# A change to a kernel

A Trainium2 kernel in Tile for eight cores. Each change is traced through the code before it is run; then its result is given, and at the end why.

## The inputs

From the reference program:

~~~python
D_MODEL = 1024
BATCH = 1
SEQ = 256
DEPTH = 2
CHUNK = 64
N_MIXERS = 2
NORM_EPS = 1e-6
ATTN_HEADS = 16
ATTN_KV_HEADS = 4
ATTN_HEAD_DIM = 64
ATTN_GROUP = ATTN_HEADS // ATTN_KV_HEADS
ATTN_WINDOW = 128
WINDOW_CHUNKS = ATTN_WINDOW // CHUNK
ROPE_THETA = 10000.0
ATTN_IN_DIM = (ATTN_HEADS + 2 * ATTN_KV_HEADS) * ATTN_HEAD_DIM
HGRN_HEADS = 8
HGRN_KEY_DIM = D_MODEL // HGRN_HEADS
HGRN_VAL_DIM = D_MODEL // HGRN_HEADS
HGRN_IN_DIM = 4 * D_MODEL
PEER_HEADS = 8
PEER_N_KEYS = 128
PEER_N_EXPERTS = PEER_N_KEYS * PEER_N_KEYS
PEER_TOPK = 16
PEER_QUERY_DIM = 256
PEER_HALF = PEER_QUERY_DIM // 2
PEER_BLOCK = 128
N_ATTN_LAYERS = (DEPTH + N_MIXERS - 1) // N_MIXERS
N_HGRN_LAYERS = DEPTH // N_MIXERS
kernel_name = "hybrid_swa_hgrn2_peer_trunk"
_drawn_inputs = setup_float32
def setup_float32(seed: int = 0) -> dict:
    key = jax.random.key(0)
    ks = jax.random.split(key, 16)
    f32 = jnp.float32
    nrm = lambda k, shape, scale: jax.random.normal(k, shape, f32) * scale
    return {
        'x': nrm(ks[0], (BATCH, SEQ, D_MODEL), 1.0),
        'mixer_norm': 1.0 + nrm(ks[1], (DEPTH, D_MODEL), 0.01),
        'attn_w_in': nrm(ks[2], (N_ATTN_LAYERS, D_MODEL, ATTN_IN_DIM), D_MODEL ** -0.5),
        'attn_sinks': nrm(ks[3], (N_ATTN_LAYERS, ATTN_HEADS), 0.5),
        'attn_w_out': nrm(ks[4], (N_ATTN_LAYERS, ATTN_HEADS * ATTN_HEAD_DIM, D_MODEL), (ATTN_HEADS * ATTN_HEAD_DIM) ** -0.5),
        'hgrn_w_in': nrm(ks[5], (N_HGRN_LAYERS, D_MODEL, HGRN_IN_DIM), D_MODEL ** -0.5),
        'hgrn_lb_raw': nrm(ks[6], (N_HGRN_LAYERS, HGRN_HEADS * HGRN_KEY_DIM), 0.5),
        'hgrn_out_norm': 1.0 + nrm(ks[7], (N_HGRN_LAYERS, HGRN_VAL_DIM), 0.01),
        'hgrn_w_out': nrm(ks[8], (N_HGRN_LAYERS, D_MODEL, D_MODEL), D_MODEL ** -0.5),
        'ffn_norm': 1.0 + nrm(ks[9], (DEPTH, D_MODEL), 0.01),
        'peer_w_q': nrm(ks[10], (DEPTH, D_MODEL, PEER_HEADS * PEER_QUERY_DIM), D_MODEL ** -0.5),
        'peer_sub_keys': nrm(ks[11], (DEPTH, PEER_HEADS, 2, PEER_N_KEYS, PEER_HALF), PEER_HALF ** -0.5),
        'peer_u': nrm(ks[12], (DEPTH, PEER_N_EXPERTS, D_MODEL), D_MODEL ** -0.5),
        'peer_v': nrm(ks[13], (DEPTH, PEER_N_EXPERTS, D_MODEL), D_MODEL ** -0.5),
        'final_norm': 1.0 + nrm(ks[14], (D_MODEL,), 0.01),
    }
def setup_float32(seed=0):
    import zlib
    import numpy as np
    out = dict(_drawn_inputs(seed))
    spreads = {}
    factors = {'mixer_norm': 6.552,
     'attn_sinks': 8.0,
     'hgrn_out_norm': 42.442,
     'ffn_norm': 25.16,
     'peer_sub_keys': 2.669,
     'peer_u': 2.932,
     'final_norm': 33.047}
    for name, (base, spread) in spreads.items():
        noise = np.random.default_rng([zlib.crc32(name.encode()), seed]).standard_normal(out[name].shape)
        drawn = base * np.exp(spread * noise) if base else spread * noise
        out[name] = __import__('jax').numpy.asarray(drawn.astype(out[name].dtype))
    for name, factor in factors.items():
        out[name] = (out[name] * factor).astype(out[name].dtype)
    return out
def setup_inputs():
    return {k: jnp.asarray(v).astype(jnp.bfloat16) for k, v in setup_float32(0).items()}
~~~

## The kernel

This version passes the check below.

~~~python
import numpy as np
import ml_dtypes
from concourse import mybir
import concourse.bass as bass
BF = mybir.dt.bfloat16
F32 = mybir.dt.float32
U16 = mybir.dt.uint16
U32 = mybir.dt.uint32
AF = mybir.ActivationFunctionType
OP = mybir.AluOpType
AX = mybir.AxisListType
RG = [list(range(8))]
NEG = -1.0e30
LNEXP = "natural_log_exp_and_others"
GELU = "gelu_and_others"
def input_shard_spec():
    e = ("core_a", "core_b", "hbm")
    return {"peer_u": (None, e, None), "peer_v": (None, e, None)}
def _tables():
    p = np.arange(128)
    bf = ml_dtypes.bfloat16
    ident = np.eye(128)
    iota = np.broadcast_to(np.arange(128)[None, :], (128, 128))
    grid = np.broadcast_to(np.repeat(np.arange(16), 16)[None, :], (128, 256))
    stack = (p[:, None] % 32 == np.arange(32)[None, :]).astype(np.float64)
    blk = (p[:, None] // 32 == np.arange(4)[None, :]).astype(np.float64)
    ones = np.ones((128, 128))
    cb = np.concatenate([ident, iota, grid, stack, blk, ones], 1).astype(bf)
    pos = np.arange(256, dtype=np.float64)
    inv = 10000.0 ** (-np.arange(0, 64, 2, dtype=np.float64) / 64)
    ang = (pos.astype(np.float32)[:, None] * inv.astype(np.float32)[None, :]).astype(np.float64)
    cos = np.concatenate([np.cos(ang), np.cos(ang)], 1).reshape(2, 128, 64).transpose(1, 0, 2).reshape(128, 128)
    sin = np.concatenate([-np.sin(ang), np.sin(ang)], 1).reshape(2, 128, 64).transpose(1, 0, 2).reshape(128, 128)
    cf = np.concatenate([ident, cos, sin], 1).astype(np.float32)
    s = p[:, None]
    t = p[None, :]
    m = []
    for l in range(7):
        m.append(((s >> (l + 1)) == (t >> (l + 1))) & (((s >> l) & 1) == 0) & (((t >> l) & 1) == 1))
    m.append(s == t)
    cm = np.stack(m, 1).reshape(128, 8 * 128).astype(np.uint16)
    d = []
    for l in range(7):
        n = 1 << l
        same = (s >> (l + 1)) == (t >> (l + 1))
        first = ((t >> l) & 1) == 0
        mid = (t >> (l + 1) << (l + 1)) + n
        d.append(same & np.where(first, (s > t) & (s < mid), (s >= mid) & (s <= t)))
    cd = np.stack(d + [s > t, d[6], s <= t], 1).reshape(128, 10 * 128).astype(bf)
    return np.ascontiguousarray(cb), np.ascontiguousarray(cf), np.ascontiguousarray(cm), np.ascontiguousarray(cd)
def kernel(tc, ins, outs):
    nc = tc.nc
    out = outs[0]
    pid = nc.partition_id()
    V, S, G, T, Y = nc.vector, nc.scalar, nc.gpsimd, nc.tensor, nc.sync
    cbn, cfn, cmn, cdn = _tables()
    cb_d = nc.inline_tensor(cbn, name="tab_bf")
    cf_d = nc.inline_tensor(cfn, name="tab_f32")
    cm_d = nc.inline_tensor(cmn, name="tab_mask")
    cd_d = nc.inline_tensor(cdn, name="tab_span")
    def exchange(dst, src, **kw):
        with tc.collective(replica_groups=RG, shared_outs=[dst], sems=1) as cc:
            (recv,) = cc.sems
            n = cc.remote_dma_broadcast_einops(dst, src, remote_sem=recv, **kw)
            cc.wait_inc(recv, n, acquire=[dst])
    def a2a(dst, src):
        exchange(dst, src, rearrange="R p S f -> S p R f")
    def gather(dst, src):
        exchange(dst, src, repeat="R p f -> S p R f")
    from contextlib import ExitStack, nullcontext
    ENG = {mybir.EngineType.PE, mybir.EngineType.Activation, mybir.EngineType.DVE}
    es = ExitStack()
    pp = es.enter_context(tc.sbuf_pool(name="pp", bufs=1))
    ps = es.enter_context(tc.psum_pool(name="ps", bufs=6))
    pt = es.enter_context(tc.psum_pool(name="pt", bufs=2))
    def bank(shape, dt=F32):
        return ps.tile(shape, dt, name="bank", tag="bank")
    cb = pp.tile([128, 676], BF, name="cb")
    cf = pp.tile([128, 384], F32, name="cf")
    cm = pp.tile([128, 8, 128], U16, name="cm")
    cd = pp.tile([128, 10, 128], BF, name="cd")
    gr = pp.tile([41, 128], BF, name="gr")
    gT = pp.tile([128, 41], F32, name="gT")
    eps = pp.tile([128, 1], F32, name="eps")
    eul = pp.tile([128, 16], F32, name="eul")
    identb = cb[:, 0:128]
    iota = cb[:, 128:256]
    grid = cb[:, 256:512].rearrange("p (i k) -> p i k", i=16)
    stack = cb[:, 512:544]
    blk = cb[:, 544:548]
    onesb = cb[:, 548:676]
    identf = cf[:, 0:128]
    cosT = cf[:, 128:256].rearrange("p (j f) -> p j f", j=2)
    sinT = cf[:, 256:384].rearrange("p (j f) -> p j f", j=2)
    ms0 = ExitStack()
    ms0.enter_context(tc.manual_schedule(engines=ENG))
    zz = pp.tile([128, 512], BF, name="zz")
    V.memset(zz[:], 0.0)
    V.memset(eps[:], 1e-6)
    V.memset(eul[:], float(np.e))
    wo = pp.tile([128, 8, 1024], BF, name="wo0", tag="wo")
    wh = pp.tile([128, 8, 4, 128], BF, name="wh")
    h = pp.tile([128, 8, 32], F32, name="h")
    kT = pp.tile([128, 2, 2, 128], BF, name="kT")
    iotaT = pp.tile([128, 128, 8], BF, name="iotaT")
    ap_ = ExitStack()
    at = ap_.enter_context(tc.sbuf_pool(name="at", bufs=1))
    xn_ = at.tile([128, 2, 1024], BF, name="xnat")
    w = at.tile([128, 8, 256], BF, name="w")
    sk = at.tile([128, 2], BF, name="sk")
    xv = ins["x"][0].rearrange("(j p) d -> p j d", p=128)
    S.dma_start(out=xn_[:, 0], in_=xv[:, 0])
    S.dma_start(out=xn_[:, 1], in_=xv[:, 1])
    S.preload_act_table_set(LNEXP)
    Y.dma_start(out=cb[:], in_=cb_d[:])
    Y.dma_start(out=gr[0:16, :], in_=ins["mixer_norm"].rearrange("l (k p) -> (l k) p", p=128))
    Y.dma_start(out=gr[16:32, :], in_=ins["ffn_norm"].rearrange("l (k p) -> (l k) p", p=128))
    Y.dma_start(out=gr[32:40, :], in_=ins["final_norm"].rearrange("(k p) -> k p", p=128))
    Y.dma_start(out=gr[40:41, :], in_=ins["hgrn_out_norm"][:, :])
    wv_ = ins["attn_w_in"][0].rearrange("(k p) c -> p k c", p=128)
    kvh = pid // 2
    for k in (slice(0, 4), slice(4, 8)):
        Y.dma_start(out=w[:, k, 0:128], in_=wv_[:, k, bass.ds(pid * 128, 128)])
        Y.dma_start(out=w[:, k, 128:192], in_=wv_[:, k, bass.ds(kvh * 64 + 1024, 64)])
        Y.dma_start(out=w[:, k, 192:256], in_=wv_[:, k, bass.ds(kvh * 64 + 1280, 64)])
    Y.dma_start(out=cf[:], in_=cf_d[:])
    Y.dma_start(out=sk[:], in_=ins["attn_sinks"][0:1, bass.ds(pid * 2, 2)].partition_broadcast(128))
    G.tensor_copy(iotaT[:], iota.unsqueeze(2).broadcast_to([128, 128, 8]))
    def gate(dst, ev):
        S.copy(dst, ev)
    def load_wq(l, ev=None):
        t = pp.tile([128, 8, 256], BF, name=f"wq{l}", tag="wq")
        if ev is not None:
            gate(t[0:1, 0, 0:1], ev)
        Y.dma_start(out=t[:], in_=ins["peer_w_q"][l].rearrange("(k p) c -> p k c", p=128)[:, :, bass.ds(pid * 256, 256)])
        return t
    def load_keys(l, ev=None):
        kn = pp.tile([128, 2, 128], BF, name="kn", tag="kn")
        if ev is not None:
            gate(kn[0:1, 0, 0:1], ev)
        Y.dma_start(out=kn[:], in_=ins["peer_sub_keys"][l, bass.ds(pid, 1)].rearrange("h c k d -> k (h c) d"))
        return kn
    def turn_keys(l, kn):
        b = pt.tile([128, 2, 128], BF, name="tb", tag="tb")
        for i in range(2):
            T.transpose(b[:, i], kn[:, i], identb)
        V.tensor_copy(kT[:, l], b[:])
    def load_wo(dst, w_, ev=None):
        wv = w_.rearrange("(k p) c -> p k c", p=128)
        for k in range(0, 8, 2):
            if ev is not None:
                gate(dst[0:1, k, 0:1], ev)
            Y.dma_start(out=dst[:, k : k + 2], in_=wv[:, k : k + 2])
    uTs, raws = {}, {}
    def load_u(l, cs, ev=None, tag="raw", bufs=4):
        uv = ins["peer_u"][l].rearrange("(e p) d -> p e d", p=128)
        for c in cs:
            raw = raws[l, c] = pp.tile([128, 2, 1024], BF, name="raw", tag=tag, bufs=bufs)
            if ev is not None:
                gate(raw[0:1, 0, 0:1], ev)
            Y.dma_start(out=raw[:], in_=uv[:, 2 * c : 2 * c + 2])
    def turn_u(l, es, eng=None):
        if l not in uTs:
            uTs[l] = pp.tile([128, 16, 8, 128], BF, name=f"uT{l}", tag="uT")
        for e in es:
            b = pt.tile([128, 8, 128], BF, name="tb", tag="tb")
            for i in range(8):
                T.transpose(b[:, i], raws[l, e // 2][:, e % 2, i * 128 : (i + 1) * 128], identb)
            if (eng or ("S", "V")[e % 2]) == "S":
                S.copy(uTs[l][:, e], b[:])
            else:
                V.tensor_copy(uTs[l][:, e], b[:])
    vts = {0: {}, 1: {}}
    def load_v(l, cs, ev=None):
        vv = ins["peer_v"][l].rearrange("(e p) d -> p e d", p=128)
        for c in cs:
            t = pp.tile([128, 2, 1024], BF, name=f"vt{l}{c}", tag="vt", bufs=11)
            if ev is not None:
                gate(t[0:1, 0, 0:1], ev)
            Y.dma_start(out=t[:], in_=vv[:, 2 * c : 2 * c + 2])
            vts[l][c] = t
    load_u(0, range(2))
    kn0 = load_keys(0)
    wq0 = load_wq(0)
    load_u(0, range(2, 4))
    load_wo(wo, ins["attn_w_out"][0])
    warm = bank([128, 512])
    def spin(n):
        for _ in range(n):
            T.matmul(warm[:], zz[:, 0:128], zz[:], start=True, stop=True)
    spin(6)
    gb = pt.tile([128, 41], BF, name="tb", tag="tb")
    T.transpose(gb[:], gr[:], identb[0:41, 0:41])
    V.tensor_copy(gT[:], gb[:])
    g_mix = [gT[:, 0:8], gT[:, 8:16]]
    g_ffn = [gT[:, 16:24], gT[:, 24:32]]
    g_fin = gT[:, 32:40]
    g_hg = gT[:, 40:41]
    sq = at.tile([128, 1024], F32, name="sq")
    ssq = at.tile([128, 2], F32, name="ssq")
    rs = at.tile([128, 2], F32, name="rs")
    xh = at.tile([128, 8, 256], BF, name="xh")
    xl0 = at.tile([128, 8, 256], BF, name="xl0")
    xT = at.tile([128, 8, 256], BF, name="xT")
    xg = at.tile([128, 2, 256], F32, name="xg")
    xo = pp.tile([128, 8, 32], BF, name="xo")
    for a in range(2):
        b = pt.tile([128, 4, 256], BF, name="tb", tag="tb")
        for k in range(4):
            for j in range(2):
                T.transpose(b[:, k, j * 128 : (j + 1) * 128], xn_[:, j, (4 * a + k) * 128 : (4 * a + k + 1) * 128], identb)
        if a == 0:
            S.copy(xT[:, 0:4], b[:])
        else:
            V.tensor_copy(xT[:, 4:8], b[:])
    for k in range(4):
        S.activation(xh[:, k], xT[:, k], AF.Copy, scale=g_mix[0][:, k : k + 1])
    for k in range(2):
        G.tensor_scalar(xg[:, k], xT[:, k], g_mix[0][:, k : k + 1], None, OP.mult)
        G.tensor_tensor(xl0[:, k], xg[:, k], xh[:, k], OP.subtract)
    for k in range(4, 8):
        V.tensor_scalar(xh[:, k], xT[:, k], g_mix[0][:, k : k + 1], None, OP.mult)
    for k in (4, 5, 6, 7, 2, 3):
        V.scalar_tensor_tensor(xl0[:, k], xT[:, k], g_mix[0][:, k : k + 1], xh[:, k], OP.mult, OP.subtract)
    V.tensor_copy(xo[:], xT[:, :, bass.ds(pid * 32, 32)])
    for j in range(2):
        S.activation(sq[:], xn_[:, j], AF.Square, accum_out=ssq[:, j : j + 1])
    S.activation(rs[:], ssq[:], AF.Ln, scale=1.0 / 1024, bias=eps[:])
    S.activation(rs[:], rs[:], AF.Exp, scale=-0.5)
    spin(6)
    qkv = [bank([128, 256]) for _ in range(2)]
    for i, xx in enumerate((xh, xl0)):
        for j in range(2):
            for n, k in enumerate((0, 1, 2, 3, 4, 5, 6, 7) if i == 0 else (4, 5, 6, 7, 2, 3, 0, 1)):
                T.matmul(qkv[j][:], xx[:, k, j * 128 : (j + 1) * 128], w[:, k], start=(n == 0 and i == 0), stop=(n == 7 and i == 1))
    cosr = at.tile([128, 2, 64], F32, name="cosr")
    sinr = at.tile([128, 2, 64], F32, name="sinr")
    nsk = at.tile([128, 2], F32, name="nsk")
    for j in range(2):
        V.tensor_scalar(cosr[:, j], cosT[:, j], rs[:, j : j + 1], None, OP.mult)
        V.tensor_scalar(sinr[:, j], sinT[:, j], rs[:, j : j + 1], None, OP.mult)
    V.tensor_scalar(nsk[:], sk[:], -1.0, None, OP.mult)
    A = at.tile([128, 2, 3, 64], F32, name="A")
    B = at.tile([128, 2, 3, 64], F32, name="B")
    C = at.tile([128, 2, 4, 64], F32, name="C")
    vw = at.tile([128, 2, 2, 2, 64], BF, name="vw")
    G.memset(vw[64:128, :, 1, 0, :], 0.0)
    TQ = [bank([128, 2, 128]) for _ in range(2)]
    qh = at.tile([128, 2, 256], BF, name="qh")
    ql = at.tile([128, 2, 256], BF, name="ql")
    for j in range(2):
        qk3 = qkv[j][:, 0:192].rearrange("p (h f) -> p h f", h=3)
        V.tensor_tensor(A[:, j], qk3, cosr[:, j].unsqueeze(1).broadcast_to([128, 3, 64]), OP.mult)
        for o, i in ((0, 32), (32, 0)):
            V.tensor_tensor(B[:, j, :, o : o + 32], qk3[:, :, i : i + 32], sinr[:, j, o : o + 32].unsqueeze(1).broadcast_to([128, 3, 32]), OP.mult)
        S.activation(vw[:, 0, 0, j], qkv[j][:, 192:256], AF.Copy, scale=rs[:, j : j + 1])
        V.tensor_tensor(C[:, j, 0:3], A[:, j], B[:, j], OP.add)
        V.tensor_tensor(C[:, j, 3], A[:, j, 2], B[:, j, 2], OP.add)
    for j in range(2):
        V.scalar_tensor_tensor(vw[:, 1, 0, j], qkv[j][:, 192:256], rs[:, j : j + 1], vw[:, 0, 0, j], OP.mult, OP.subtract)
    for i in range(2):
        G.tensor_copy(vw[0:64, i, 1], vw[0:64, i, 0])
        G.tensor_copy(vw[64:128, i, 1, 1], vw[64:128, i, 0, 0])
    sc = [[bank([128, 128]) for _ in range(2)] for _ in range(2)]
    for hh in range(2):
        V.memset(sc[0][hh][0:64, 64:128], NEG)
    for j in range(2):
        for g in range(2):
            T.transpose(TQ[j][:, g], C[:, j, 2 * g : 2 * g + 2, :].rearrange("p h f -> p (h f)"), identf)
        jc = slice(j * 128, (j + 1) * 128)
        S.copy(qh[:, :, jc], TQ[j][:])
        V.tensor_tensor(ql[:, :, jc], TQ[j][:], qh[:, :, jc], OP.subtract)
    mx = at.tile([128, 2, 2], F32, name="mx")
    nm = at.tile([128, 2, 2], F32, name="nm")
    se = at.tile([128, 2, 2], F32, name="se")
    den = at.tile([128, 2, 2], F32, name="den")
    P = at.tile([128, 2, 2, 128], F32, name="P")
    Pn = at.tile([128, 2, 2, 128], F32, name="Pn")
    ph = at.tile([128, 2, 2, 128], BF, name="ph")
    pl = at.tile([128, 2, 2, 128], BF, name="pl")
    for j in range(2):
        for hh in range(2):
            r = slice(64 * hh, 64 * hh + 64)
            for c in (2 * j, 2 * j + 1):
                par = c % 2
                o = slice(64 * par, 64 * par + 64)
                cs = slice(c * 64, c * 64 + 64)
                if par:
                    pieces = [(slice(0, 128), slice((c - 1) * 64, (c + 1) * 64))]
                else:
                    pieces = [(slice(0, 64), cs)]
                    if c:
                        pieces.append((slice(64, 128), slice((c - 1) * 64, c * 64)))
                for oc, kc in pieces:
                    for i, (a, b) in enumerate(((qh, qh), (qh, ql), (ql, qh))):
                        T.matmul(sc[j][hh][o, oc], a[r, 0, cs], b[r, 1, kc], start=(i == 0), stop=(i == 2))
        for hh in range(2):
            V.tensor_reduce(mx[:, j, hh : hh + 1], sc[j][hh][:], AX.X, OP.max)
        V.scalar_tensor_tensor(nm[:, j], mx[:, j], -0.125, nsk[:], OP.mult, OP.min)
        V.tensor_tensor(se[:, j], nm[:, j], nsk[:], OP.subtract)
        for hh in range(2):
            S.activation(P[:, j, hh], sc[j][hh][:], AF.Exp, scale=0.125, bias=nm[:, j, hh : hh + 1], accum_out=den[:, j, hh : hh + 1])
        S.activation(se[:, j], se[:, j], AF.Exp)
    turn_u(0, [0], "S")
    PT = [bank([128, 2, 128]) for _ in range(2)]
    for j in range(2):
        V.tensor_tensor(den[:, j], den[:, j], se[:, j], OP.add)
        V.reciprocal(den[:, j], den[:, j])
        for hh in range(2):
            V.tensor_scalar(Pn[:, j, hh], P[:, j, hh], den[:, j, hh : hh + 1], None, OP.mult)
            T.transpose(PT[j][:, hh], Pn[:, j, hh], identf)
    for j in range(2):
        S.copy(ph[:, j], PT[j][:])
        V.tensor_tensor(pl[:, j], PT[j][:], ph[:, j], OP.subtract)
    oT = bank([128, 256])
    for c in range(4):
        for hh in range(2):
            j, par = c // 2, c % 2
            vv = vw[:, :, 1 - par, j]
            src = slice(64 * par, 64 * par + 64)
            for i, (a, b) in enumerate(((0, ph), (1, ph), (0, pl))):
                T.matmul(oT[64 * hh : 64 * hh + 64, c * 64 : c * 64 + 64], vv[:, a], b[:, j, hh, src], start=(i == 0), stop=(i == 2))
    osb = at.tile([128, 8, 2, 32], BF, name="osb")
    oT8 = oT[:].rearrange("p (s t) -> p s t", s=8)
    S.copy(osb[:, :, 0], oT8)
    V.tensor_tensor(osb[:, :, 1], oT8, osb[:, :, 0], OP.subtract)
    orc = pp.tile([128, 8, 2, 32], BF, name="orc")
    a2a(orc[:].rearrange("p r a t -> p r (a t)"), osb[:].rearrange("p s a t -> p s (a t)"))
    load_u(0, range(4, 7), osb[0:1, 0, 1, 0:1], "vt", 11)
    turn_keys(0, kn0)
    turn_u(0, range(1, 4))
    load_u(0, range(7, 8))
    def proj_out(rc, n):
        po = bank([128, 8, n * 32])
        for d in range(8):
            for k in range(8):
                T.matmul(po[:, d], wo_cur[0][:, k, d * 128 : (d + 1) * 128], rc[:, k], start=(k == 0), stop=(k == 7))
        return po
    wo_cur = [wo]
    po = proj_out(orc[:].rearrange("p r a t -> p r (a t)"), 2)
    V.tensor_tensor(h[:], xo[:], po[:, :, 0:32], OP.add)
    V.tensor_tensor(h[:], h[:], po[:, :, 32:64], OP.add)
    ap_.close()
    ms0.close()
    pinned = []
    def pin_after(ins, table):
        with tc.issue_after(ins.ins):
            pinned.append(S.preload_act_table_set(table))
    def behind():
        return tc.issue_after(pinned.pop().ins) if pinned else nullcontext()
    def norm(pool, gain, fill=lambda: None):
        hs = pool.tile([128, 8, 32], BF, name="hs")
        hg = pool.tile([128, 8, 32], F32, name="hg")
        rb = pool.tile([128, 32], F32, name="rb")
        S.activation(hs[:], h[:], AF.Square)
        V.tensor_tensor(hg[:], h[:], gain.unsqueeze(2).broadcast_to([128, 8, 32]), OP.mult)
        ss = bank([128, 32])
        for k in range(8):
            T.matmul(ss[:], onesb, hs[:, k], start=(k == 0), stop=(k == 7))
        fill()
        S.activation(rb[:], ss[:], AF.Ln, scale=1.0 / 1024, bias=eps[:])
        pin_after(S.activation(rb[:], rb[:], AF.Exp, scale=-0.5), GELU)
        return hg[:], rb[:].unsqueeze(1).broadcast_to([128, 8, 32])
    class Half:
        def __init__(self, hf, gain, use):
            self.hf, self.gain, self.use = hf, gain, use
        def s1(self):
            hv = h[:, :, self.hf * 16 : self.hf * 16 + 16]
            self.hs = pp.tile([128, 8, 16], BF, name="hhs")
            self.hg = pp.tile([128, 8, 16], F32, name="hhg")
            with behind():
                S.activation(self.hs[:], hv, AF.Square)
            V.tensor_tensor(self.hg[:], hv, self.gain.unsqueeze(2).broadcast_to([128, 8, 16]), OP.mult)
        def s2(self):
            ss = bank([128, 16])
            for k in range(8):
                T.matmul(ss[:], onesb, self.hs[:, k], start=(k == 0), stop=(k == 7))
            rb = pp.tile([128, 16], F32, name="hrb")
            S.activation(rb[:], ss[:], AF.Ln, scale=1.0 / 1024, bias=eps[:])
            S.activation(rb[:], rb[:], AF.Exp, scale=-0.5)
            self.xb = pp.tile([128, 8, 16], BF, name="hxb", bufs=2)
            V.tensor_tensor(self.xb[:], self.hg[:], rb[:].unsqueeze(1).broadcast_to([128, 8, 16]), OP.mult)
        def s3(self):
            self.use(self.hf, self.xb)
    def peer(l, wqt, hook, halves, idle, pre, mid=lambda: None):
        with tc.manual_schedule(engines=ENG):
            peer_body(l, wqt, hook, halves, idle, pre, mid)
    def peer_body(l, wqt, hook, halves, idle, pre, mid):
        vt = vts[l]
        with tc.sbuf_pool(name=f"pe{l}", bufs=1, reuse_waits="tile") as pe:
            am = pe.tile([128, 2, 3, 128], BF, name="am")
            V.memset(am[:], 0.0)
            nrm = norm(pe, g_ffn[l], lambda: turn_u(0, [4], "V") if l == 0 else None)
            xb = pe.tile([128, 8, 32], BF, name="xb")
            V.tensor_tensor(xb[:], *nrm, OP.mult)
            xa = pe.tile([128, 8, 256], BF, name="xa")
            parts = [xa]
            if l == 0:
                xf = pe.tile([128, 8, 32], F32, name="xf")
                V.tensor_tensor(xf[:], *nrm, OP.mult)
                xlo = pe.tile([128, 8, 32], BF, name="xlo")
                V.tensor_tensor(xlo[:], xf[:], xb[:], OP.subtract)
                xl = pe.tile([128, 8, 256], BF, name="xl")
                parts.append(xl)
                with tc.collective(replica_groups=RG, shared_outs=[xa[:], xl[:]], sems=2) as cc:
                    ns = []
                    for sem, dst, src in zip(cc.sems, (xa, xl), (xb, xlo)):
                        ns.append(cc.remote_dma_broadcast_einops(dst[:], src[:].rearrange("p k t -> p (k t)"), remote_sem=sem, repeat="R p f -> S p R f"))
                    for sem, dst, n in zip(cc.sems, (xa, xl), ns):
                        cc.wait_inc(sem, n, acquire=[dst[:]])
            else:
                gather(xa[:], xb[:].rearrange("p k t -> p (k t)"))
            pre(lambda: hook("gather", parts[-1][0:1, 0, 0:1]))
            uT = uTs[l]
            xr = xa[:].rearrange("p r (k t) -> p r k t", k=8)
            q1 = pe.tile([128, 2, 2, 8, 16], BF, name="q1")
            q2 = pe.tile([128, 2, 2, 8, 16], BF, name="q2")
            qps = [bank([128, 256]) for _ in range(2)]
            for i, xx in enumerate(parts):
                xv_ = xx[:].rearrange("p r (k t) -> p r k t", k=8)
                for c in range(2):
                    for k in range(8):
                        T.matmul(qps[c][:], wqt[:, k, c * 128 : (c + 1) * 128], xv_[:, :, k], start=(i == 0 and k == 0), stop=(i == len(parts) - 1 and k == 7))
            for c in range(2):
                qv = qps[c][:].rearrange("p (r h t) -> p h r t", r=8, h=2)
                S.copy(q1[:, c], qv)
                if l == 0:
                    V.tensor_tensor(q2[:, c], qv, q1[:, c], OP.subtract)
            lists = []
            gds = []
            sv, si, ss_, Ls, lrs, cvs = {}, {}, {}, {}, {}, {}
            act = pe.tile([128, 8, 16, 32], BF, name="act")
            def scores(hf):
                sp = bank([128, 2, 128])
                qq = (q1, q2) if l == 0 else (q1,)
                for c in range(2):
                    for i, q in enumerate(qq):
                        T.matmul(sp[:, c], q[:, c, hf].rearrange("p r t -> p (r t)"), kT[:, l, c], start=(i == 0), stop=(i == len(qq) - 1))
                ss_[hf] = pe.tile([128, 2, 128], F32, name="s", bufs=2)
                S.copy(ss_[hf][:], sp[:])
            def run(ops):
                for f in ops:
                    f()
            def weave(a, b):
                r, b = [], list(b)
                for i, f in enumerate(a):
                    r.append(f)
                    if i in (1, 2, 3, 5, 6, 11, 13, 14, 15, 17):
                        r += b[:1]
                        b = b[1:]
                return r + b
            def top1(hf):
                s = ss_[hf]
                v = sv[hf] = pe.tile([128, 2, 16], F32, name="sv", bufs=2)
                ix = si[hf] = pe.tile([128, 2, 16], U16, name="si", bufs=2)
                tmp = pe.tile([128, 2, 128], F32, name="tmp", bufs=2)
                cc = lambda f: [lambda c=c: f(c) for c in range(2)]
                return (
                    cc(lambda c: V.max(v[:, c, 0:8], s[:, c]))
                    + cc(lambda c: V.match_replace(tmp[:, c], v[:, c, 0:8], s[:, c], -3.0e38))
                    + cc(lambda c: V.max(v[:, c, 8:16], tmp[:, c]))
                    + cc(lambda c: V.max_index(ix[:, c, 0:8], v[:, c, 0:8], s[:, c]))
                    + cc(lambda c: V.max_index(ix[:, c, 8:16], v[:, c, 8:16], tmp[:, c]))
                )
            def top2(hf):
                v = sv[hf]
                t = lambda shape, dt, name, bufs=2: pe.tile(shape, dt, name=name, bufs=bufs)
                sif = t([128, 2, 16], BF, "sif")
                cand = t([128, 136], F32, "cand")
                ctmp = t([128, 136], F32, "ctmp")
                cv = t([128, 16], F32, "cv")
                ci = t([128, 16], U16, "ci")
                dv = t([128, 16], F32, "dv")
                z = t([128, 1], F32, "z")
                L = t([128, 3, 16], F32, "L")
                ij = t([128, 2, 16], U16, "ij")
                ijb = t([128, 2, 16], BF, "ijb")
                jb = t([128, 2, 16], BF, "jb")
                eq = t([128, 2, 16, 16], BF, "eq", 1)
                pr = t([128, 2, 16, 16], BF, "pr", 1)
                return [
                    lambda: V.tensor_scalar(cand[:, 0:16], v[:, 1], v[:, 0, 0:1], None, OP.add),
                    lambda: V.tensor_tensor(cand[:, 16:136].rearrange("p (a b) -> p a b", b=8), v[:, 0, 1:16].unsqueeze(2).broadcast_to([128, 15, 8]), v[:, 1, 0:8].unsqueeze(1).broadcast_to([128, 15, 8]), OP.add),
                    lambda: V.max(cv[:, 0:8], cand[:]),
                    lambda: V.match_replace(ctmp[:], cv[:, 0:8], cand[:], -3.0e38),
                    lambda: V.max(cv[:, 8:16], ctmp[:]),
                    lambda: V.max_index(ci[:, 0:8], cv[:, 0:8], cand[:]),
                    lambda: V.tensor_scalar(dv[:], cv[:], cv[:, 0:1], None, OP.subtract),
                    lambda: V.max_index(ci[:, 8:16], cv[:, 8:16], ctmp[:]),
                    lambda: V.tensor_copy(sif[:], si[hf][:]),
                    lambda: V.tensor_scalar(ij[:, 0], ci[:], 3, None, OP.logical_shift_right),
                    lambda: V.tensor_scalar(ij[:, 1], ci[:], 7, None, OP.bitwise_and),
                    lambda: G.tensor_tensor(L[:, 0], eul[:], dv[:], OP.pow),
                    lambda: V.tensor_copy(jb[:], ij[:]),
                    lambda: V.tensor_scalar(ijb[:, 0], jb[:, 0], -1.0, 0.0, OP.add, OP.max),
                    lambda: V.tensor_scalar(ijb[:, 1], jb[:, 0], 1.0, 8.0, OP.is_equal, OP.mult),
                    lambda: V.tensor_tensor(ijb[:, 1], ijb[:, 1], jb[:, 1], OP.add),
                    lambda: V.tensor_tensor(eq[:], grid.unsqueeze(1).broadcast_to([128, 2, 16, 16]), ijb[:].unsqueeze(2).broadcast_to([128, 2, 16, 16]), OP.is_equal),
                    lambda: V.tensor_tensor(pr[:], eq[:], sif[:].unsqueeze(3).broadcast_to([128, 2, 16, 16]), OP.mult),
                    lambda: V.tensor_reduce(L[:, 1:3], pr[:].rearrange("p c i k -> p c k i"), AX.X, OP.add),
                    lambda: V.tensor_reduce(z[:], L[:, 0], AX.X, OP.add),
                    lambda: V.reciprocal(z[:], z[:]),
                    lambda: V.tensor_scalar(L[:, 0], L[:, 0], z[:], None, OP.mult),
                    lambda: V.tensor_copy(am[:, hf, :, bass.ds(pid * 16, 16)], L[:]),
                ]
            def send_lists(hf):
                lp = bank([128, 3, 128])
                for q in range(3):
                    T.matmul(lp[:, q], am[:, hf, q], identb, start=True, stop=True)
                lsb = pe.tile([128, 8, 3, 16], BF, name="lsb", bufs=2)
                S.copy(lsb[:].rearrange("p r q t -> p q r t"), lp[:].rearrange("p q (r t) -> p q r t", r=8))
                lrs[hf] = pe.tile([128, 8, 48], BF, name="lr", bufs=2)
                a2a(lrs[hf][:], lsb[:].rearrange("p r q t -> p r (q t)"))
            oh = {}
            def onehots(hf):
                lr = lrs[hf]
                lq = bank([128, 48])
                for r in range(8):
                    T.matmul(lq[:], identb, lr[:, r], start=(r == 0), stop=(r == 7))
                ls = pe.tile([128, 3, 16], BF, name="ls", bufs=2)
                V.tensor_copy(ls[:].rearrange("p q t -> p (q t)"), lq[:])
                oh[hf] = ls, [], []
            def onehots8(hf, p):
                ls, bts, as_ = oh[hf]
                bc_ = lambda q: ls[:, q, 8 * p : 8 * p + 8].unsqueeze(1).broadcast_to([128, 128, 8])
                bt = pe.tile([128, 128, 8], BF, name=f"bt{p}")
                a_ = pe.tile([128, 128, 8], BF, name=f"a_{p}")
                V.tensor_tensor(a_[:], iotaT[:], bc_(1), OP.is_equal)
                V.tensor_tensor(bt[:], iotaT[:], bc_(2), OP.is_equal)
                V.tensor_tensor(a_[:], a_[:], bc_(0), OP.mult)
                bts.append(bt)
                as_.append(a_)
            gs = {}
            def gates(hf, p):
                if p == 0:
                    gs[hf] = pe.tile([128, 8, 16, 16], BF, name="g")
                g = gs[hf]
                bt, a_ = oh[hf][1][p], oh[hf][2][p]
                for t4 in (0, 4):
                    b = bank([128, 4, 128])
                    for i in range(4):
                        T.matmul(b[:, i], bt[:, :, t4 + i], a_[:, :, t4 + i], start=True, stop=True)
                    ov = g[:].rearrange("p s i t -> p (s i) t")[:, :, 8 * p + t4 : 8 * p + t4 + 4]
                    iv = b[:].rearrange("p t i -> p i t")
                    if p == 0 or t4 == 0:
                        S.copy(ov, iv)
                    else:
                        V.tensor_copy(ov, iv)
            def send_gates(hf):
                gd = pe.tile([128, 8, 16, 16], BF, name="gd")
                a2a(gd[:].rearrange("p r i t -> p r (i t)"), gs[hf][:].rearrange("p s i t -> p s (i t)"))
                return gd
            def acts(*units, between=lambda: None):
                for u in units:
                    e = 2 * u
                    b = bank([128, 2, 256])
                    for i in range(2):
                        for k in range(8):
                            T.matmul(b[:, i], uT[:, e + i, k], xr[:, :, k], start=(k == 0), stop=(k == 7))
                        if i == 0:
                            between()
                    with behind():
                        last = S.activation(act[:, :, e : e + 2].rearrange("p r e t -> p e r t"), b[:].rearrange("p e (r t) -> p e r t", r=8), AF.Gelu)
                return last
            def gated(hf, gd):
                H = [pe.tile([128, 8, 8, 16], BF, name=f"H{i}", bufs=2) for i in range(2)]
                for i in range(2):
                    e = slice(8 * i, 8 * i + 8)
                    V.tensor_tensor(H[i][:], gd[:, :, e], act[:, :, e, hf * 16 : hf * 16 + 16], OP.mult)
                pv = pe.tile([128, 8, 8, 16], BF, name="pv")
                return H, pv
            def down(dh, H, pv, after={}, fine=False):
                b = None
                for d in range(4):
                    if d == 0 or fine and d == 2:
                        b = bank([128, 4, 128])
                    col = (dh * 4 + d) * 128
                    for e in range(16):
                        T.matmul(b[:, d], vt[e // 2][:, e % 2, col : col + 128], H[e // 8][:, :, e % 8, :], start=(e == 0), stop=(e == 15))
                    for f in after.get(d, ()):
                        f()
                    if d == 3 or fine and d == 1:
                        d0 = d - 1 if fine else 0
                        ov = pv[:, :, dh * 4 + d0 : dh * 4 + d + 1].rearrange("p s d t -> p d s t")
                        iv = b[:, d0 : d + 1].rearrange("p d (s t) -> p d s t", s=8)
                        if dh == 0 or fine and d == 1:
                            V.tensor_copy(ov, iv)
                        else:
                            S.copy(ov, iv)
            def send_out(pv):
                rv = pe.tile([128, 8, 128], BF, name="rv")
                a2a(rv[:], pv[:].rearrange("p s d t -> p s (d t)"))
                return rv
            def add_out(hf, rv):
                sm = bank([128, 8, 16])
                for r in range(8):
                    T.matmul(sm[:], identb, rv[:, r], start=(r == 0), stop=(r == 7))
                hv = h[:, :, hf * 16 : hf * 16 + 16]
                V.tensor_tensor(hv, hv, sm[:], OP.add)
            scores(0)
            scores(1)
            acts(0, 1)
            run(top1(0))
            run(weave(top2(0), top1(1)))
            acts(2)
            acts(3, between=lambda: send_lists(0))
            mid()
            t2 = top2(1)
            acts(4)
            run(t2[:10])
            onehots(0)
            onehots8(0, 0)
            hook("lists0", lrs[0][0:1, 0, 0:1])
            acts(5)
            gates(0, 0)
            onehots8(0, 1)
            acts(6, between=lambda: gates(0, 1))
            gd0 = send_gates(0)
            run(t2[10:])
            last = acts(7)
            pin_after(last, LNEXP)
            send_lists(1)
            H0, pv0 = gated(0, gd0)
            def late():
                onehots(1)
                onehots8(1, 0)
                onehots8(1, 1)
                hook("lists1", lrs[1][0:1, 0, 0:1])
            down(0, H0, pv0, {0: [late], 2: [lambda: gates(1, 0)], 3: [lambda: gates(1, 1)]})
            gd1 = send_gates(1)
            down(1, H0, pv0)
            rv0 = send_out(pv0)
            H1, pv1 = gated(1, gd1)
            hook("g1", gd1[0:1, 0, 0, 0:1])
            ha, hb = halves
            down(0, H1, pv1, {1: [lambda: add_out(0, rv0), ha.s1], 3: [ha.s2]})
            down(1, H1, pv1, {1: [ha.s3]}, fine=True)
            rv1 = send_out(pv1)
            idle()
            add_out(1, rv1)
            hb.s1()
            hb.s2()
            hb.s3()
    whv = ins["hgrn_w_in"][0].rearrange("(k p) (q c) -> p k q c", p=128, q=4)
    nxt = {}
    def load_wh(qs, ev):
        for q in qs:
            gate(wh[0:1, 0, q, 0:1], ev)
            Y.dma_start(out=wh[:, :, q], in_=whv[:, :, q, bass.ds(pid * 128, 128)])
    def hook0(name, ev):
        if name == "gather":
            load_v(0, range(0, 8), ev)
            load_wh((1, 0, 2, 3), ev)
        elif name == "lists0":
            load_u(1, range(0, 3), ev)
        elif name == "lists1":
            load_u(1, range(3, 4), ev)
            gate(cm[0:1, 0, 0:1], ev)
            Y.dma_start(out=cm[:], in_=cm_d[:].rearrange("p (l t) -> p l t", l=8))
            gate(cd[0:1, 0, 0:1], ev)
            Y.dma_start(out=cd[:], in_=cd_d[:].rearrange("p (l t) -> p l t", l=10))
        elif name == "g1":
            nxt["kn"] = load_keys(1, ev)
            nxt["wq"] = load_wq(1, ev)
            nxt["wo"] = pp.tile([128, 8, 1024], BF, name="wo1", tag="wo")
            load_wo(nxt["wo"], ins["hgrn_w_out"][0], ev)
            load_v(1, range(0, 1), ev)
    def hook1(name, ev):
        pass
    xah = [pp.tile([128, 8, 128], BF, name=f"xah{hf}") for hf in range(2)]
    ph_ = {}
    def spread(hf, xb):
        gather(xah[hf][:], xb[:].rearrange("p k t -> p (k t)"))
    def mix_in(hf):
        xr = xah[hf][:].rearrange("p r (k t) -> p r k t", k=8)
        for n, q in (("f", 1), ("q", 0), ("i", 2), ("g", 3)):
            if hf == 0:
                ph_[n] = bank([128, 256])
            dst = ph_[n][:].rearrange("p (r h t) -> p h r t", r=8, h=2)[:, hf]
            for k in range(8):
                T.matmul(dst, wh[:, k, q], xr[:, :, k], start=(k == 0), stop=(k == 7))
    halves0 = [Half(hf, g_mix[1], spread) for hf in range(2)]
    half_a = lambda: mix_in(0)
    def pre0(loads):
        turn_u(0, range(5, 12))
        loads()
        turn_u(0, range(12, 14))
    def pre1(loads):
        turn_u(1, range(12, 16))
    peer(0, wq0, hook0, halves0, half_a, pre0, mid=lambda: turn_u(0, range(14, 16), "S"))
    wo1 = nxt["wo"]
    wq1 = nxt["wq"]
    ms = ExitStack()
    ms.enter_context(tc.manual_schedule(engines=ENG))
    orc2 = pp.tile([128, 8, 32], BF, name="orc2")
    with tc.sbuf_pool(name="hg", bufs=1, reuse_waits="tile") as hp:
        Sm = hp.tile([128, 2, 128], BF, name="Sm")
        V.memset(Sm[:], 0.0)
        turn_keys(1, nxt["kn"])
        turn_u(1, range(0, 8))
        mix_in(1)
        pf, pq, pi, pg = [ph_[n] for n in "fqig"]
        ev = xah[1][0:1, 0, 0:1]
        load_u(1, range(4, 8), ev)
        load_v(1, range(1, 5), ev)
        f32t = lambda name: hp.tile([128, 256], F32, name=name)
        bft = lambda name: hp.tile([128, 256], BF, name=name)
        def absv(dst, src):
            S.activation(dst[:], src[:], AF.Abs)
        def softplus(dst, src):
            S.activation(dst[:], src[:], AF.Exp, scale=-1.0)
            S.activation(dst[:], dst[:], AF.Ln, bias=1.0)
        def logsig(dst, x, sp_):
            V.scalar_tensor_tensor(dst[:], x[:], 0.0, sp_[:], OP.min, OP.subtract)
        af, lf = f32t("af"), f32t("lf")
        absv(af, pf)
        softplus(af, af)
        logsig(lf, pf, af)
        lh = hp.tile([128, 2, 256], BF, name="lh")
        V.tensor_copy(lh[:, 0], lf[:])
        V.tensor_tensor(lh[:, 1], lf[:], lh[:, 0], OP.subtract)
        lt = pt.tile([128, 2, 2, 128], BF, name="tb", tag="tb")
        for i in range(2):
            for j in range(2):
                T.transpose(lt[:, i, j], lh[:, i, j * 128 : (j + 1) * 128], identb)
        lT = hp.tile([128, 2, 2, 128], BF, name="lT")
        V.tensor_copy(lT[:], lt[:])
        aq, lq = f32t("aq"), f32t("lq")
        absv(aq, pq)
        softplus(aq, aq)
        logsig(lq, pq, aq)
        kk = f32t("kk")
        V.tensor_tensor(kk[:], lf[:], pf[:], OP.subtract)
        kb, qb = bft("kb"), bft("qb")
        S.activation(lq[:], lq[:], AF.Exp)
        S.activation(kb[:], kk[:], AF.Exp)
        V.tensor_tensor(qb[:], pq[:], lq[:], OP.mult)
        vT = bft("vT")
        E = hp.tile([128, 8, 256], BF, name="E")
        zq = hp.tile([128, 8, 256], BF, name="zq")
        zk = hp.tile([128, 8, 256], BF, name="zk")
        S7 = hp.tile([128, 128], BF, name="S7")
        def span(a):
            b = bank([128, 2, 2, 128])
            for j in range(2):
                m = cd[:, 8:10] if a == 3 and j == 1 else cd[:, 2 * a : 2 * a + 2]
                for i in range(2):
                    T.matmul(b[:, :, j], lT[:, i, j], m, start=(i == 0), stop=(i == 1))
            S.activation(E[:, 2 * a : 2 * a + 2].rearrange("p l t -> p (l t)"), b[:].rearrange("p l j t -> p (l j t)"), AF.Exp)
        def scaled(a):
            for z, w_ in ((zk, kb), (zq, qb)):
                V.tensor_tensor(z[:, 2 * a : 2 * a + 2], E[:, 2 * a : 2 * a + 2], w_[:].unsqueeze(1).broadcast_to([128, 2, 256]), OP.mult)
        def pairs(a):
            b = bank([128, 2, 2, 128])
            for i in range(2):
                l = 2 * a + i
                lhs = zk[:, l] if l < 7 else kb[:]
                rhs = zq[:, l] if l < 7 else qb[:]
                for j in range(2):
                    js = slice(j * 128, (j + 1) * 128)
                    T.matmul(b[:, i, j], lhs[:, js], rhs[:, js], start=True, stop=True)
            return b
        def take(a, b):
            for i in range(2):
                V.copy_predicated(Sm[:], cm[:, 2 * a + i].unsqueeze(1).broadcast_to([128, 2, 128]), b[:, i])
        span(3)
        span(2)
        S.copy(vT[:], pi[:])
        scaled(3)
        span(1)
        b3 = pairs(3)
        b7 = bank([128, 128])
        T.matmul(b7[:], zk[:, 7, 0:128], zq[:, 7, 128:256], start=True, stop=True)
        scaled(2)
        take(3, b3)
        span(0)
        b2 = pairs(2)
        S.copy(S7[:], b7[:])
        vp = pt.tile([128, 2, 128], BF, name="tb", tag="tb")
        for j in range(2):
            T.transpose(vp[:, j], vT[:, j * 128 : (j + 1) * 128], identb)
        scaled(1)
        take(2, b2)
        b1 = pairs(1)
        vb = hp.tile([128, 2, 128], BF, name="vb")
        S.copy(vb[:], vp[:])
        ag, lg = f32t("ag"), f32t("lg")
        absv(ag, pg)
        softplus(ag, ag)
        scaled(0)
        take(1, b1)
        b0 = pairs(0)
        logsig(lg, pg, ag)
        S.activation(lg[:], lg[:], AF.Exp)
        take(0, b0)
        o = bank([128, 256])
        T.matmul(o[:, 128:256], vb[:, 0], S7[:], start=True, stop=False)
        T.matmul(o[:, 128:256], vb[:, 1], Sm[:, 1], start=False, stop=True)
        T.matmul(o[:, 0:128], vb[:, 0], Sm[:, 0], start=True, stop=True)
        os_ = bft("os_")
        S.activation(os_[:], o[:], AF.Square)
        sgg = f32t("sgg")
        V.scalar_tensor_tensor(sgg[:], pg[:], g_hg, lg[:], OP.mult, OP.mult)
        og = f32t("og")
        V.tensor_tensor(og[:], o[:], sgg[:], OP.mult)
        ss = bank([128, 256])
        T.matmul(ss[:], onesb, os_[:], start=True, stop=True)
        rb = f32t("rb2")
        S.activation(rb[:], ss[:], AF.Ln, scale=1.0 / 128, bias=eps[:])
        S.activation(rb[:], rb[:], AF.Exp, scale=-0.5)
        ob = hp.tile([128, 8, 32], BF, name="ob")
        V.tensor_tensor(ob[:].rearrange("p s t -> p (s t)"), og[:], rb[:], OP.mult)
        a2a(orc2[:], ob[:])
        turn_u(1, range(8, 12))
        load_v(1, range(5, 8), ob[0:1, 0, 0:1])
    wo_cur[0] = wo1
    po = proj_out(orc2[:], 1)
    V.tensor_tensor(h[:], h[:], po[:], OP.add)
    ms.close()
    def finish(hf, yb):
        yt = pt.tile([16, 8, 128], BF, name="tb", tag="tb")
        for k in range(8):
            T.transpose(yt[:, k], yb[:, k], identb)
        ys = pp.tile([16, 1024], BF, name="ys", tag=f"xah{hf}")
        yv = yt[:].rearrange("p k d -> p (k d)")
        S.copy(ys[:, 0:512], yv[:, 0:512])
        V.tensor_copy(ys[:, 512:1024], yv[:, 512:1024])
        ya = pp.tile([16, 8, 1024], BF, name="ya", tag=("wo", "uT")[hf])
        gather(ya[:], ys[:])
        Y.dma_start(out=out[0].rearrange("(r h t) d -> h t r d", r=8, h=2)[hf], in_=ya[:])
    halves1 = [Half(hf, g_fin, finish) for hf in range(2)]
    peer(1, wq1, hook1, halves1, lambda: None, pre1)
    es.close()
~~~

## The check

Each version is built for the chip and then run in the instruction-level simulator with its race detector on. The run must end, and the outputs must be finite and agree with the reference within bounds. A version can fail by a data race, a semaphore race, a deadlock, NaN or inf, wrong values, a read of memory that it has not written, or a refusal by the build. The simulator fills memory that was never written with NaN and refuses most reads of bytes that still belong to an earlier tile. Tile gives a tile its slot at its first write; tiles of one tag take their slots in the order in which the code first writes them, while other ready work may be reordered; a deadlock over slots is found when the kernel is built.

## Change 1, to the kernel above

~~~diff
--- before.py
+++ after.py
@@ -184,8 +184,8 @@
     wq0 = load_wq(0)
     load_u(0, range(2, 4))
     load_wo(wo, ins["attn_w_out"][0])
-    warm = bank([128, 512])
     def spin(n):
+        warm = bank([128, 512])
         for _ in range(n):
             T.matmul(warm[:], zz[:, 0:128], zz[:], start=True, stop=True)
     spin(6)
@@ -390,7 +390,7 @@
         with tc.sbuf_pool(name=f"pe{l}", bufs=1, reuse_waits="tile") as pe:
             am = pe.tile([128, 2, 3, 128], BF, name="am")
             V.memset(am[:], 0.0)
-            nrm = norm(pe, g_ffn[l], lambda: turn_u(0, [4], "V") if l == 0 else None)
+            nrm = norm(pe, g_ffn[l], lambda: turn_u(l, [4 if l == 0 else 10], "V"))
             xb = pe.tile([128, 8, 32], BF, name="xb")
             V.tensor_tensor(xb[:], *nrm, OP.mult)
             xa = pe.tile([128, 8, 256], BF, name="xa")
@@ -606,11 +606,16 @@
             acts(3, between=lambda: send_lists(0))
             mid()
             t2 = top2(1)
-            acts(4)
             run(t2[:10])
-            onehots(0)
-            onehots8(0, 0)
-            hook("lists0", lrs[0][0:1, 0, 0:1])
+            def first():
+                onehots(0)
+                onehots8(0, 0)
+                hook("lists0", lrs[0][0:1, 0, 0:1])
+            if l == 0:
+                first()
+                acts(4)
+            else:
+                acts(4, between=first)
             acts(5)
             gates(0, 0)
             onehots8(0, 1)
@@ -633,13 +638,17 @@
             H1, pv1 = gated(1, gd1)
             hook("g1", gd1[0:1, 0, 0, 0:1])
             ha, hb = halves
-            down(0, H1, pv1, {1: [lambda: add_out(0, rv0), ha.s1], 3: [ha.s2]})
-            down(1, H1, pv1, {1: [ha.s3]}, fine=True)
+            down(0, H1, pv1, {3: [lambda: add_out(0, rv0), ha.s1]})
+            down(1, H1, pv1, {0: [ha.s2], 1: [ha.s3]}, fine=True)
             rv1 = send_out(pv1)
             idle()
             add_out(1, rv1)
             hb.s1()
+            if l == 1:
+                spin(4)
             hb.s2()
+            if l == 1:
+                spin(4)
             hb.s3()
     whv = ins["hgrn_w_in"][0].rearrange("(k p) (q c) -> p k q c", p=128, q=4)
     nxt = {}
@@ -650,11 +659,12 @@
     def hook0(name, ev):
         if name == "gather":
             load_v(0, range(0, 8), ev)
-            load_wh((1, 0, 2, 3), ev)
+            load_wh((1, 0), ev)
         elif name == "lists0":
-            load_u(1, range(0, 3), ev)
+            load_wh((2, 3), ev)
+            load_u(1, range(0, 2), ev)
         elif name == "lists1":
-            load_u(1, range(3, 4), ev)
+            load_u(1, range(2, 3), ev)
             gate(cm[0:1, 0, 0:1], ev)
             Y.dma_start(out=cm[:], in_=cm_d[:].rearrange("p (l t) -> p l t", l=8))
             gate(cd[0:1, 0, 0:1], ev)
@@ -664,7 +674,7 @@
             nxt["wq"] = load_wq(1, ev)
             nxt["wo"] = pp.tile([128, 8, 1024], BF, name="wo1", tag="wo")
             load_wo(nxt["wo"], ins["hgrn_w_out"][0], ev)
-            load_v(1, range(0, 1), ev)
+            load_u(1, range(3, 4), ev)
     def hook1(name, ev):
         pass
     xah = [pp.tile([128, 8, 128], BF, name=f"xah{hf}") for hf in range(2)]
@@ -686,7 +696,7 @@
         loads()
         turn_u(0, range(12, 14))
     def pre1(loads):
-        turn_u(1, range(12, 16))
+        turn_u(1, range(11, 16))
     peer(0, wq0, hook0, halves0, half_a, pre0, mid=lambda: turn_u(0, range(14, 16), "S"))
     wo1 = nxt["wo"]
     wq1 = nxt["wq"]
@@ -697,12 +707,12 @@
         Sm = hp.tile([128, 2, 128], BF, name="Sm")
         V.memset(Sm[:], 0.0)
         turn_keys(1, nxt["kn"])
-        turn_u(1, range(0, 8))
+        turn_u(1, range(0, 6))
         mix_in(1)
         pf, pq, pi, pg = [ph_[n] for n in "fqig"]
         ev = xah[1][0:1, 0, 0:1]
         load_u(1, range(4, 8), ev)
-        load_v(1, range(1, 5), ev)
+        load_v(1, range(0, 5), ev)
         f32t = lambda name: hp.tile([128, 256], F32, name=name)
         bft = lambda name: hp.tile([128, 256], BF, name=name)
         def absv(dst, src):
@@ -811,7 +821,7 @@
         ob = hp.tile([128, 8, 32], BF, name="ob")
         V.tensor_tensor(ob[:].rearrange("p s t -> p (s t)"), og[:], rb[:], OP.mult)
         a2a(orc2[:], ob[:])
-        turn_u(1, range(8, 12))
+        turn_u(1, range(6, 10))
         load_v(1, range(5, 8), ob[0:1, 0, 0:1])
     wo_cur[0] = wo1
     po = proj_out(orc2[:], 1)
@@ -829,5 +839,5 @@
         gather(ya[:], ys[:])
         Y.dma_start(out=out[0].rearrange("(r h t) d -> h t r d", r=8, h=2)[hf], in_=ya[:])
     halves1 = [Half(hf, g_fin, finish) for hf in range(2)]
-    peer(1, wq1, hook1, halves1, lambda: None, pre1)
+    peer(1, wq1, hook1, halves1, lambda: spin(10), pre1)
     es.close()
~~~

### Trace

1. The diff, hunk by hunk.
- `spin` now takes a `bank` per call instead of one shared `warm`.
- The `fill` of `norm` becomes `turn_u(l, [4 if l == 0 else 10], "V")`, which uses tag `tb` and `uT1` in layer 1.
- `acts(4)` moves after `run(t2[:10])`. The list work becomes `first()`, placed before `acts(4)` in layer 0 and inside it in layer 1.
- `add_out(0, rv0)` and `ha.s1` move to d=3 of the first `down`, and `ha.s2` to d=0 of the second.
- `spin(4)` runs around `hb.s2()` in layer 1.
- `hook0` loads `wh` parts 2 and 3 at "lists0". Layer-1 `raw` chunks are now 0,1 at "lists0", 2 at "lists1" and 3 at "g1". `load_v(1, range(0, 1))` leaves "g1".
- `pre1` turns experts 11..15.
- The HGRN section turns 0..5 before `mix_in(1)` and 6..9 after the exchange, and loads `vt` chunks 0..4 of layer 1.
- `idle` of layer 1 becomes `spin(10)`.

2. `spin`. Each call writes one bank, `warm[:]`, with [128, 512] fp32, exactly 2 KiB. The operand `zz` lives in `pp` and is set by `V.memset(zz[:], 0.0)`. Nothing reads the result, so the slot frees when its matmuls finish. At `spin(10)` the pending bank tiles are those of `down`, whose readers come earlier in V and S order. `hb.s2` takes its bank after the first `spin(4)`. Six slots suffice here.

3. Expert coverage in layer 1. The turns are 0..5, 6..9, then 10 in `norm`, then 11..15 in `pre1`: all sixteen, once each. Expert 10 reads `raws[1, 5]`, loaded in the HGRN section before `norm` of layer 1. `uT1` shares tag `uT` with `uT0`; its first write follows the last `acts` of layer 0 in PE order, and S has issued those reads. No expert is missing.

4. `first()`. Is `lrs[0]` in place? `acts(3, between=lambda: send_lists(0))` sets it earlier. In layer 1 the nested call takes bank `lq` while the bank of `acts(4)` is open. V evacuates `lq` by `V.tensor_copy(ls[:]...)`, which depends only on matmuls already issued. `hook1` does nothing. Two open banks of six is harmless.

5. `add_out` at d=3. It takes `sm` with the `down` bank still open, and V reads `sm` before `V.tensor_copy(ov, iv)` reads that bank. Neither waits on later PE work. `ha.s1` writes `hhs` and `hhg` before `ha.s2` reads them at d=0 of the next call, and `ha.s3` at d=1 reads `hxb` from `ha.s2`. The LNEXP preload pinned after `acts(7)` is still popped by `ha.s1`. Order holds.

6. `wh`. `mix_in(0)` reads q=1,0,2,3 in `idle` of layer 0. Parts 2 and 3 are loaded at "lists0", much earlier in program order, and the tile has its own tag. Written before read.

7. Tag `vt`, 11 slots. Layer-0 chunks u4, u5, u6 take three and `vts[0]` takes eight, making 11. Layer-1 `vt` chunks 0, 1, 2 need u4..u6, turned as experts 8..13 in `pre0`. Chunks 3, 4 need `vts[0]` 0 and 1, last read in the `down` calls of layer 0. All releases precede the gates.

8. Tag `raw`, `bufs=4`, in first-write order. Layer 0 writes c0, c1, c2, c3, then c7 (c4..c6 went to `vt`). c7 needs c0, turned by `turn_u(0, [0], "S")` and `turn_u(0, range(1, 4))`. Layer-1 c0 at "lists0" needs layer-0 c1 (experts 2,3). c1 needs c2 (4,5), turned in `norm` and `pre0`. c2 at "lists1" needs c3 (6,7), from `pre0`. c3 at "g1" needs c7 (14,15), turned in `mid`. All four slots now hold layer-1 c0..c3.

9. Next in the HGRN section: `turn_u(1, range(0, 6))`, `mix_in(1)`, then `load_u(1, range(4, 8), ev)`. The turn covers experts 0..5, which is chunks 0, 1, 2, so three slots free. c4 takes c0's, c5 takes c1's, c6 takes c2's. Which slot is there for c7? Only layer-1 c3, whose readers are the transposes of experts 6 and 7. In the earlier code `range(0, 8)` had turned those before this load; now they sit in `turn_u(1, range(6, 10))`, after `a2a(orc2[:], ob[:])`.

10. Does c7 block anything? Its first write is `gate(raw[0:1, 0, 0:1], ev)`, an `S.copy`, under `ms.enter_context(tc.manual_schedule(engines=ENG))`, which names Activation, PE and DVE. Those three streams therefore keep the written order, and the gate cannot slip behind later S work.
- S: gate of c7 waits for the transposes of 6 and 7; after it come `absv(af, pf)` and `softplus(af, af)`.
- V: `logsig(lf, pf, af)` needs `af` from S, then makes `lh`.
- PE: `T.transpose(lt[:, i, j], lh[...], identb)` needs `lh`; all later PE work, through `span` and `pairs` up to `turn_u(1, range(6, 10))`, stands behind it.
So S waits for PE, PE for V, and V for S.

11. Can another release break the cycle? The tag has no fifth slot, and no other reader of `raws[1, 3]` exists that could free it sooner. The DMA queue cannot help, since the gate itself is the write that needs the slot. The cycle holds on every timing.

12. Weighing. The arithmetic, the banks and the read-before-write checks close. The `raw` ring does not: eight layer-1 chunks over four slots with only three turned before the fourth reuse. The forecast is a deadlock over slots in the HGRN section, most likely reported when the kernel is built, before any value or race could matter.

Verdict before the run: it deadlocks (chance of passing: 4 in 100).

### Result

The version deadlocked.

~~~text
concourse.bass_interp.DeadlockException: Deadlock detected!
Tile raw_1695 (needed by I-1696, InstTensorCopy from kernel.py::130) is waiting for a slot of tag 'raw' (without tag= or offset=, a tile's tag is its name) of pool 'pp' (bufs=4); all of that tag's slots are held by raw_1337, raw_1686, raw_1689, raw_1692.
If the tiles on a line above must be live at the same time, raise bufs= for their tag or give some of them another tag.
Core 0, ins I-1697, InstDMACopy from kernel.py::161 deadlocked waiting for instruction I-1696, InstTensorCopy from kernel.py::130 to complete in instruction I-1697
Core 0, ins I-1699, InstTensorCopy from kernel.py::130 deadlocked waiting for instruction I-1696, InstTensorCopy from kernel.py::130 to start in instruction I-1699
Core 0, ins I-1700, InstDMACopy from kernel.py::180 deadlocked waiting for instruction I-1699, InstTensorCopy from kernel.py::130 to complete in instruction I-1700
Core 0, ins I-1702, InstTensorCopy from kernel.py::130 deadlocked waiting for instruction I-1699, InstTensorCopy from kernel.py::130 to start in instruction I-1702
Core 0, ins I-1703, InstDMACopy from kernel.py::180 deadlocked waiting for instruction I-1702, InstTensorCopy from kernel.py::130 to complete in instruction I-1703
Core 0, ins I-1708, InstTensorCopy from kernel.py::130 deadlocked waiting for in
~~~

## Trying a fix

Steps 9 to 11 found it. `raw_1695` is layer-1 chunk 7; `raw_1337` is chunk 3, and `raw_1686`, `raw_1689`, `raw_1692` are chunks 4 to 6. I-1696 is its `gate`. Its load must follow the turns of experts 6 and 7. The message is cut.

~~~diff
--- before.py
+++ after.py
@@ -712,5 +712,5 @@
         pf, pq, pi, pg = [ph_[n] for n in "fqig"]
         ev = xah[1][0:1, 0, 0:1]
-        load_u(1, range(4, 8), ev)
+        load_u(1, range(4, 7), ev)
         load_v(1, range(0, 5), ev)
         f32t = lambda name: hp.tile([128, 256], F32, name=name)
@@ -823,4 +823,5 @@
         a2a(orc2[:], ob[:])
         turn_u(1, range(6, 10))
+        load_u(1, range(7, 8), ob[0:1, 0, 0:1])
         load_v(1, range(5, 8), ob[0:1, 0, 0:1])
     wo_cur[0] = wo1
~~~

Chunks 4, 5 and 6 take the slots that experts 0 to 5 free. Chunk 7 is now gated after the transposes of experts 6 and 7, and before `pre1` turns experts 14 and 15. No tile is added, so the space totals stay. The `vt` ring still counts eleven, with layer-0 readers finished. The remaining risk is a fault in the moved `first()`, `add_out` or `spin` calls that the deadlock hid; their orders close on paper. Chance of passing: 88 in 100.

The patched version passed the check.

The run confirms that the moved load ends the deadlock and that the rest of change 1 passes with it; the patched version was not run on a chip. The patch cures the fault and keeps the later turns of experts 6 to 9. It gives up the early request for chunk 7, which now waits for `ob`. The run did not test whether the gate on `ob` is needed.

## Why change 1 failed

The deciding rule comes from the check's statement: a tile takes its slot at its first write. For chunk 7 that write is the copy in `gate`, and `manual_schedule` holds it ahead of the S work that leads to the release it waits for. Before the change, `turn_u(1, range(0, 8))` stood ahead of `load_u(1, range(4, 8), ev)` and let all four slots of `raw` go.

On a chip. The build stops while the instructions are being ordered, so no program exists and nothing reaches a chip.

The trace in hindsight. The forecast was right, and steps 9 to 11 decided it. The message confirms the slot wait and the next gate behind it; its text is cut off before any V or PE link, so those rest on the code. The patched version passed once chunk 7 was requested after the turns of experts 6 and 7, which bears the cause out.

Step 3 is false in "S has issued those reads": the reads of `uT0` in `acts` are `T.matmul(b[:, i], uT[:, e + i, k], ...)`, on PE, and the first write of `uT1` is the `S.copy` of expert 0. The conclusion stands, since Tile tracks that release. The slot counts of steps 7, 8 and 9 recount correctly. The trace named no second fault, and the run showed none.

To carry over. When a change moves the last reads that free a pool tag's slots to a later point, count the slots free at each load of that tag, and check whether the first write of the extra tile sits on an in-order engine ahead of the work that releases the slot.
